# Buffer placement for the residual rows in the output tail of the MLP down-projection

A Trainium2 kernel in Tile, reviewed for correctness before it was run.

## The reference

~~~python
import math
import jax
import jax.numpy as jnp
from jax import lax
import numpy as np
D_MODEL = 1024
BATCH = 1
SEQ = 1024
DEPTH = 1
HYENA_WIDTH = D_MODEL // 2
ATTN_WIDTH = D_MODEL - HYENA_WIDTH
ATTN_HEAD_DIM = 64
ATTN_HEADS = ATTN_WIDTH // (2 * ATTN_HEAD_DIM)
IN_WIDTH = 3 * HYENA_WIDTH + 3 * ATTN_WIDTH
FILTER_EMB_DIM = 33
FILTER_ORDER = 64
FILTER_TARGET = 1e-2
FILTER_FAST_DECAY_PCT = 0.3
FILTER_SLOW_DECAY_PCT = 1.5
D_FF = 4 * D_MODEL
ROPE_THETA = 10000.0
Q_BLOCK = 128
NORM_EPS = 1e-6
SUBLN_EPS = 1e-5
kernel_name = 'hybrid_hyena_diffattn_encoder_block'
F32 = jnp.float32
def rms_norm(x, gain, eps=NORM_EPS):
    xf = x.astype(F32)
    y = xf * lax.rsqrt(jnp.mean(xf * xf, axis=-1, keepdims=True) + eps)
    return (y * gain.astype(F32)).astype(x.dtype)
def short_conv_centred(u, w, b):
    L = u.shape[1]
    up = jnp.pad(u, ((0, 0), (1, 1), (0, 0)))
    return up[:, 0:L] * w[0] + up[:, 1:L + 1] * w[1] + up[:, 2:L + 2] * w[2] + b
def hyena_positional_features(L):
    bands = (FILTER_EMB_DIM - 1) // 2
    t = jnp.linspace(0.0, 1.0, L, dtype=F32)[:, None]
    w = (2.0 * math.pi / L) * jnp.arange(L, dtype=F32)[:, None]
    f = jnp.linspace(1e-4, bands - 1, bands, dtype=F32)[None, :]
    fw = f * w
    return jnp.concatenate([t, jnp.cos(fw), -jnp.sin(fw)], axis=-1)
def hyena_decay_window(L):
    t = jnp.linspace(0.0, 1.0, L, dtype=F32)[:, None]
    max_decay = math.log(FILTER_TARGET) / FILTER_FAST_DECAY_PCT
    min_decay = math.log(FILTER_TARGET) / FILTER_SLOW_DECAY_PCT
    deltas = jnp.linspace(min_decay, max_decay, HYENA_WIDTH, dtype=F32)[None, :]
    return jnp.exp(-t * jnp.abs(deltas))
def implicit_filters(z, decay, w1, b1, w2, b2, w3, b3, w4, freq):
    freq = freq.astype(F32)
    h = jnp.sin(freq * (z @ w1.astype(F32) + b1.astype(F32)))
    h = jnp.sin(freq * (h @ w2.astype(F32) + b2.astype(F32)))
    h = jnp.sin(freq * (h @ w3.astype(F32) + b3.astype(F32)))
    h = (h @ w4.astype(F32)).reshape(z.shape[0], 2, HYENA_WIDTH)
    h = h * decay[:, None, :]
    return h[:, 0], h[:, 1]
def fft_conv(u, h):
    L = u.shape[1]
    n = 2 * L
    uf = jnp.fft.rfft(u, n=n, axis=1)
    hf = jnp.fft.rfft(h, n=n, axis=0)
    return jnp.fft.irfft(uf * hf[None], n=n, axis=1)[:, :L]
def bidirectional_long_conv(u, h_fwd, h_bwd, bias):
    u32 = u.astype(F32)
    y_fwd = fft_conv(u32, h_fwd)
    y_bwd = jnp.flip(fft_conv(jnp.flip(u32, axis=1), h_bwd), axis=1)
    return y_fwd + y_bwd + u32 * bias.astype(F32)
def hyena_mixer(u, conv_w, conv_b, h_fwd, h_bwd, filt_bias):
    u = short_conv_centred(u, conv_w, conv_b)
    x0, x1, v = jnp.split(u, 3, axis=-1)
    y = bidirectional_long_conv(v * x1, h_fwd, h_bwd, filt_bias)
    return (y * x0.astype(F32)).astype(u.dtype)
def rope_tables(L):
    inv = ROPE_THETA ** (-jnp.arange(0, ATTN_HEAD_DIM, 2, dtype=F32) / ATTN_HEAD_DIM)
    ang = jnp.arange(L, dtype=F32)[:, None] * inv[None, :]
    ang = jnp.concatenate([ang, ang], axis=-1)
    return jnp.cos(ang), jnp.sin(ang)
def apply_rope(x, cos, sin):
    x = x.astype(F32)
    x1, x2 = jnp.split(x, 2, axis=-1)
    rot = jnp.concatenate([-x2, x1], axis=-1)
    return x * cos[None, :, None, None, :] + rot * sin[None, :, None, None, :]
def differential_attention(q, k, v, lam):
    B, S = q.shape[0], q.shape[1]
    nb = S // Q_BLOCK
    qb = q.reshape(B, nb, Q_BLOCK, ATTN_HEADS, 2, ATTN_HEAD_DIM).transpose(1, 0, 3, 4, 2, 5)
    kt = k.transpose(0, 2, 3, 1, 4)
    vt = v.astype(F32).transpose(0, 2, 1, 3)
    def block(q_blk):
        s = jnp.einsum('bhcqd,bhcsd->bhcqs', q_blk, kt)
        p = jax.nn.softmax(s, axis=-1)
        w = p[:, :, 0] - lam * p[:, :, 1]
        return jnp.einsum('bhqs,bhse->bhqe', w, vt)
    o = lax.map(block, qb)
    return o.transpose(1, 0, 3, 2, 4).reshape(B, S, ATTN_HEADS, 2 * ATTN_HEAD_DIM)
def setup_inputs(seed: int = 0) -> dict:
    key = jax.random.key(seed)
    ks = jax.random.split(key, 32)
    def nrm(k, shape, std):
        return std * jax.random.normal(k, shape, F32)
    def gain(k, n):
        return 1.0 + nrm(k, (DEPTH, n), 0.01)
    return {
        'x': jax.random.normal(ks[0], (BATCH, SEQ, D_MODEL), F32),
        'attn_pre_gain': gain(ks[1], D_MODEL),
        'attn_post_gain': gain(ks[2], D_MODEL),
        'w_in': nrm(ks[3], (DEPTH, D_MODEL, IN_WIDTH), D_MODEL ** -0.5),
        'conv_w': nrm(ks[4], (DEPTH, 3, 3 * HYENA_WIDTH), 3 ** -0.5),
        'conv_b': nrm(ks[5], (DEPTH, 3 * HYENA_WIDTH), 0.02),
        'filt_w1': nrm(ks[6], (DEPTH, FILTER_EMB_DIM, FILTER_ORDER), FILTER_EMB_DIM ** -0.5),
        'filt_b1': nrm(ks[7], (DEPTH, FILTER_ORDER), 0.1),
        'filt_w2': nrm(ks[8], (DEPTH, FILTER_ORDER, FILTER_ORDER), FILTER_ORDER ** -0.5),
        'filt_b2': nrm(ks[9], (DEPTH, FILTER_ORDER), 0.1),
        'filt_w3': nrm(ks[10], (DEPTH, FILTER_ORDER, FILTER_ORDER), FILTER_ORDER ** -0.5),
        'filt_b3': nrm(ks[11], (DEPTH, FILTER_ORDER), 0.1),
        'filt_w4': nrm(ks[12], (DEPTH, FILTER_ORDER, 2 * HYENA_WIDTH), 0.02),
        'filt_freq': 1.0 + nrm(ks[13], (DEPTH, FILTER_ORDER), 0.01),
        'filt_bias': nrm(ks[14], (DEPTH, HYENA_WIDTH), 1.0),
        'lam_q1': nrm(ks[15], (DEPTH, ATTN_HEAD_DIM), 0.1),
        'lam_k1': nrm(ks[16], (DEPTH, ATTN_HEAD_DIM), 0.1),
        'lam_q2': nrm(ks[17], (DEPTH, ATTN_HEAD_DIM), 0.1),
        'lam_k2': nrm(ks[18], (DEPTH, ATTN_HEAD_DIM), 0.1),
        'subln_gain': gain(ks[19], 2 * ATTN_HEAD_DIM),
        'w_out': nrm(ks[20], (DEPTH, HYENA_WIDTH + ATTN_WIDTH, D_MODEL), (HYENA_WIDTH + ATTN_WIDTH) ** -0.5),
        'mlp_pre_gain': gain(ks[21], D_MODEL),
        'mlp_post_gain': gain(ks[22], D_MODEL),
        'w_up': nrm(ks[23], (DEPTH, D_MODEL, D_FF), D_MODEL ** -0.5),
        'w_down': nrm(ks[24], (DEPTH, D_FF, D_MODEL), D_FF ** -0.5),
    }
def reference(x, attn_pre_gain, attn_post_gain, w_in, conv_w, conv_b, filt_w1, filt_b1, filt_w2, filt_b2,
              filt_w3, filt_b3, filt_w4, filt_freq, filt_bias, lam_q1, lam_k1, lam_q2, lam_k2, subln_gain,
              w_out, mlp_pre_gain, mlp_post_gain, w_up, w_down):
    B, S, _ = x.shape
    z = hyena_positional_features(S)
    decay = hyena_decay_window(S)
    cos, sin = rope_tables(S)
    scale = ATTN_HEAD_DIM ** -0.5
    for l in range(DEPTH):
        h = rms_norm(x, attn_pre_gain[l])
        proj = h @ w_in[l]
        u_hy = proj[..., :3 * HYENA_WIDTH]
        q, k, v = jnp.split(proj[..., 3 * HYENA_WIDTH:], 3, axis=-1)
        h_fwd, h_bwd = implicit_filters(z, decay, filt_w1[l], filt_b1[l], filt_w2[l], filt_b2[l],
                                        filt_w3[l], filt_b3[l], filt_w4[l], filt_freq[l])
        y_hy = hyena_mixer(u_hy, conv_w[l], conv_b[l], h_fwd, h_bwd, filt_bias[l])
        q = apply_rope(q.reshape(B, S, ATTN_HEADS, 2, ATTN_HEAD_DIM), cos, sin) * scale
        k = apply_rope(k.reshape(B, S, ATTN_HEADS, 2, ATTN_HEAD_DIM), cos, sin)
        v = v.reshape(B, S, ATTN_HEADS, 2 * ATTN_HEAD_DIM)
        lam_init = 0.8 - 0.6 * math.exp(-0.3 * l)
        lam = (jnp.exp(jnp.sum(lam_q1[l].astype(F32) * lam_k1[l].astype(F32)))
               - jnp.exp(jnp.sum(lam_q2[l].astype(F32) * lam_k2[l].astype(F32))) + lam_init)
        o = differential_attention(q, k, v, lam)
        o = rms_norm(o, subln_gain[l], SUBLN_EPS) * (1.0 - lam_init)
        y_attn = o.reshape(B, S, ATTN_WIDTH).astype(x.dtype)
        mix = jnp.concatenate([y_hy, y_attn], axis=-1) @ w_out[l]
        x = x + rms_norm(mix, attn_post_gain[l])
        h = rms_norm(x, mlp_pre_gain[l])
        y = jnp.square(jax.nn.relu(h @ w_up[l])) @ w_down[l]
        x = x + rms_norm(y, mlp_post_gain[l])
    return x
_first_inputs = setup_inputs
def setup_inputs(seed=0):
    import zlib
    import numpy as np
    out = dict(_first_inputs(seed))
    spreads = {}
    factors = {'attn_pre_gain': 10.722,
     'attn_post_gain': 38.949,
     'filt_freq': 8.0,
     'lam_k1': 21.609,
     'lam_k2': 37.626,
     'subln_gain': 64.0,
     'mlp_pre_gain': 52.516,
     'mlp_post_gain': 61.947,
     'conv_b': 5.595,
     'lam_q1': 5.043,
     'lam_q2': 3.303}
    for name, (base, spread) in spreads.items():
        noise = np.random.default_rng([zlib.crc32(name.encode()), seed]).standard_normal(out[name].shape)
        drawn = base * np.exp(spread * noise) if base else spread * noise
        out[name] = jnp.asarray(drawn.astype(out[name].dtype))
    for name, factor in factors.items():
        out[name] = (out[name] * factor).astype(out[name].dtype)
    return out
_narrow_inputs = setup_inputs
def setup_inputs(seed=0):
    out = dict(_narrow_inputs(seed))
    wider = {'attn_post_gain': 5.67,
     'lam_k2': 12.0,
     'subln_gain': 12.0,
     'mlp_pre_gain': 6.35,
     'mlp_post_gain': 7.49}
    for name, times in wider.items():
        mean = out[name].mean()
        out[name] = (mean + times * (out[name] - mean)).astype(out[name].dtype)
    return out
_drawn_inputs = setup_inputs
def setup_inputs(seed=0):
    import zlib
    import numpy as np
    out = dict(_drawn_inputs(seed))
    spreads = {}
    factors = {'lam_k2': 8.0, 'subln_gain': 8.0, 'conv_b': 2.673}
    for name, (base, spread) in spreads.items():
        noise = np.random.default_rng([zlib.crc32(name.encode()), seed]).standard_normal(out[name].shape)
        drawn = base * np.exp(spread * noise) if base else spread * noise
        out[name] = jnp.asarray(drawn.astype(out[name].dtype))
    for name, factor in factors.items():
        out[name] = (out[name] * factor).astype(out[name].dtype)
    return out
~~~

## The kernel before

This version deadlocked:

~~~text
DeadlockException: Deadlock detected!
Tile xo6_10663 (needed by I-10664, InstDMACopy from kernel.py::1317) is waiting for a slot of tag 'W' of pool 'S' (bufs=6); all of that tag's slots are held by xo0_10405, xo1_10431, xo2_10457, xo3_10482, xo4_10614, xo5_10638.
Tile so7_10681 (needed by I-10685, InstActivation from kernel.py::1319) is waiting for a slot of tag 'sq' of pool 'sm' (bufs=4); all of that tag's slots are held by so0_10404, so2_10456, so4_10613, so6_10662.
If the tiles on a line above must be live at the same time, raise bufs= for their tag or give some of them another tag.
  line 1571, in kernel: with tile.TileContext(nc, schedule_with_timeline_sim=True) as tc:
~~~

Parts that the change does not touch are left out, as marked.

~~~python
import math
import concourse.bass as bass
import concourse.tile as tile
from concourse import mybir
from concourse.masks import make_identity
from concourse._compat import with_exitstack
F32 = mybir.dt.float32
F32R = mybir.dt.float32r
I32 = mybir.dt.int32
AF = mybir.ActivationFunctionType
ALU = mybir.AluOpType
AX = mybir.AxisListType
PSUM = bass.MemoryType.PSUM
P = 128
D = 1024
L = 1024
KT = D // P
HW = 512
NH = 4
DH = 64
NF = 32
EPS = 1e-6
SUB_EPS = 1e-5
ORDER = (4, 8, "mlp", 5, 9, "s0", 6, 10, "s1", 7, 11)
LAG = 2
LAG2 = 4
CONV_LAG = 8.0
EHS = "PV"
EWG = ("VPPVVVVVV", "PPVVVVVVV")
EWU = ("V" * 9, "V" * 9)
EUV = "VPVPVPVV"
ELV = "PP"
EIV = "PPP"
EYC = "AP"
EWO = "PP"
EWL = "AV"
WL = 5
PSTEP = (11, 12, 15, 16, 19, 20, 23, 24)
VSTEP = (0, 1, 2, 3, 4, 5, 6, 7)
WSTEP = (25, 26, 27, 28, 29, 31, 32, 33)
NB = (1, 3)
LAGW = 2
SPL = (2, 1)
LDI = 3
STK = 3
TAIL = ((0, 0, (0, 1)), (1, 0, (2, 3)), (2, 0, (4, 5)), (3, 0, (6,)), (4, 1, (0, 1, 2, 3)), (5, 0, (7,)), (5, 1, (4, 5, 6, 7)))
LASTCUT = ((0, 512), (512, 256), (768, 256))
ET = mybir.EngineType
MAN = {ET.PE, ET.DVE, ET.Activation}
HALF = math.sqrt(0.5)
LAM_INIT = 0.8 - 0.6 * math.exp(0.0)
MAGIC = 12582912.0
PI_LO = 3.1415925
# ... lines 54 to 57 left out
def encoder_block(ctx, tc, a, out):
# ... lines 59 to 61 left out
    V = nc.vector
    G = nc.gpsimd
    cp = ctx.enter_context(tc.tile_pool(name="cp", bufs=1))
    sm = ctx.enter_context(tc.tile_pool(name="sm", bufs=4))
    S = ctx.enter_context(tc.tile_pool(name="S", bufs=1))
    ps = ctx.enter_context(tc.tile_pool(name="ps", bufs=1, space=PSUM))
    turn = [0]
    NBUF = {"A": 32, "B": 12, "W": 6, "T": 8, "U": 6}
    def slot(tag, shape, dt, name):
        return S.tile(shape, dt, tag=tag, bufs=NBUF[tag], name=name)
    def bank(name, tag=None):
# ... lines 73 to 75 left out
        return ps.tile([P, 512], F32, tag=tag, bufs=2 if tag == "t" else 1, name=name)
    def bank2(name):
        return ps.tile([P, 1024], F32, tag="b2", bufs=2, name=name)
    def f32(t):
        return t.bitcast(F32)
    def rsqrt(v, n, name):
        r = sm.tile([P, n], F32, tag=f"rs_r{n}", bufs=2, name=name + "_r")
        h = sm.tile([P, n], F32, tag=f"rs_h{n}", bufs=2, name=name + "_h")
        t = sm.tile([P, n], F32, tag=f"rs_t{n}", bufs=2, name=name + "_t")
# ... lines 85 to 96 left out
    def mean_rstd(ssq, n, name):
        v = sm.tile([P, n], F32, tag="rs_v", name=name + "_v")
        r = sm.tile([P, n], F32, tag="rs_r", name=name + "_r")
        t = sm.tile([P, n], F32, tag="rs_t", name=name + "_t")
# ... lines 101 to 117 left out
    eps_t = cp.tile([P, 1], F32, name="eps_t")
    V.memset(eps_t, EPS)
    warm = cp.tile([P, 1], F32, name="warm")
    act(out=warm, in_=eps_t, func=AF.Sqrt)
    ident = cp.tile([P, P], F32, name="ident")
    make_identity(nc, ident)
    ones = cp.tile([P, 1], F32, name="ones")
# ... lines 125 to 145 left out
    cols = cp.tile([P, 64], F32, name="cols")
    sub8 = cp.tile([P, 1], F32, name="sub8")
    gcols = cp.tile([P, 8], F32, name="gcols")
# ... lines 149 to 207 left out
    ssq = cp.tile([P, 8], F32, name="ssq")
# ... lines 209 to 286 left out
    SLOT = [((0, 2, 1, 3)[j % 4], j // 4) for j in range(8)]
# ... lines 288 to 290 left out
    RE, IM = slice(0, 256), slice(256, 512)
    ADD, SUB, MUL = ALU.add, ALU.subtract, ALU.mult
# ... lines 293 to 364 left out
    def filter_mlp():
# ... lines 366 to 394 left out
        ws = [cp.tile([P, 2, HW], F32R, tag=f"gb{s + 1}", name=f"ws{s}") for s in range(2)]
        rounded("A", ws[0], wsd)
        less("P", ws[1], wsd, ws[0])
        hs = [sm.tile([P, 512], F32R, tag="gr", bufs=2, name=f"h3{g}") for g in range(2)]
# ... lines 399 to 443 left out
    def conv_unit(hf, uv):
        c0, nm = hf * 256, f"u{hf}"
        bk, cp_ = {}, {}
        def fetch(j, copy=None):
# ... lines 448 to 450 left out
            if copy:
                cp_[j] = sm.tile([P, 512], F32, tag="gr", bufs=2, name=f"{copy}{j}{nm}")
# ... lines 453 to 594 left out
    rope = [cp.tile([P, L], F32, tag=f"gb{i + 1}", name=f"rope{i}") for i in range(2)]
# ... lines 596 to 725 left out
    def inverse_split(j, hf):
# ... lines 727 to 738 left out
        else:
            sm_, df_ = (IM, RE) if j == 1 else (RE, IM)
            sd = sm.tile([P, 512], F32, tag="gr", bufs=2, name=f"sd{j}{hf}")
# ... lines 742 to 776 left out
    lsum = cp.tile([P, 2], F32, name="lsum")
# ... lines 778 to 781 left out
    lexp = cp.tile([P, 2], F32, name="lexp")
    act(out=lexp, in_=lsum, func=AF.Exp)
    nlam = cp.tile([P, 1], F32, name="nlam")
# ... lines 785 to 799 left out
    def score(n):
        hd, qt = divmod(n, 8)
        nm = f"{hd}_{qt}"
        if qt == 0:
            soft[hd, "r0"] = sm.tile([P, 8], F32, tag="r0s", name=f"r0s{hd}")
        soft["m", n] = sm.tile([P, 2], F32, tag="nmax", name="nm" + nm)
        soft["r", n] = sm.tile([P, 2], F32, tag="r1", name="r1" + nm)
# ... lines 807 to 842 left out
    def values(n):
        h, i = divmod(n, 4)
        hd = h // 2
        if i == 0:
            soft["ov", h] = bank(f"o{h}", "o")
            if h % 2 == 0:
                soft["ss", hd] = sm.tile([P, 8], F32, tag="oss", name=f"oss{hd}")
# ... lines 850 to 862 left out
    def norm_scale(hd, hfs):
        n, c0 = 4 * len(hfs), 4 * hfs[0]
        v = sm.tile([P, n], F32, tag=f"rs_v{n}", bufs=2, name=f"vsl{hd}{c0}")
# ... lines 866 to 892 left out
    def out_weights(k, eng):
# ... lines 894 to 896 left out
        for h_ in range(2):
            sl = slice(h_ * 512, h_ * 512 + 512)
            raw = sm.tile([P, 512], F32, tag="gr", bufs=2, name=f"wo_raw{k}{h_}")
# ... lines 900 to 904 left out
    NQ = 8 * NH
# ... lines 906 to 1014 left out
    gb1 = cp.tile([P, D], F32, tag="gb1", name="gb1")
    nc.sync.dma_start(out=gb1, in_=a["attn_post_gain"].broadcast_to([P, D]))
    gb2 = cp.tile([P, D], F32, tag="gb2", name="gb2")
    nc.sync.dma_start(out=gb2, in_=a["mlp_pre_gain"].broadcast_to([P, D]))
    SINGLE = ("tt", "ox")
# ... lines 1020 to 1022 left out
    def post_load(i):
        xt = slot("T", [P, D], F32, f"xr{i}")
        nc.sync.dma_start(out=xt, in_=xv[i])
        res[i] = (xt, slot("B", [P, D], F32, f"mt{i}"), sm.tile([P, 2], F32, tag="sq", name=f"sq{i}"))
    def post_square(i):
        xt, t, sq = res[i]
        junk = sm.tile([P, D], mybir.dt.bfloat16, tag="gr", bufs=2, name=f"ms{i}")
# ... lines 1030 to 1053 left out
    XB = {}
    XF = {}
# ... lines 1056 to 1060 left out
    def norm2_split(i):
# ... lines 1062 to 1074 left out
        b12 = sm.tile([P, 512], F32, tag="gr", bufs=2, name=f"b12{i}")
# ... lines 1076 to 1098 left out
    NP = NF // 2
    EARLY = 6
    gd = [tc.dram_tile([P, L], F32, name=f"gu{f}") for f in range(NF)]
    SG = 8
    gsd = {p: tc.dram_tile([P, 3, 512], F32, name=f"gs{p}") for p in range(SG, NP)}
    XOF = {1: "B11", 2: "B21", 3: "B22", 4: "T4", 5: "T1", 6: "T2", 7: "T3"}
    WOF = {1: "A11", 2: "A12", 3: "S4", 4: "A22", 5: "S1", 6: "S2", 7: "S3"}
    WTAG = {"A11": "W", "A12": "W", "A22": "W", "S1": "B", "S2": "B", "S3": "B", "S4": "T"}
# ... lines 1107 to 1115 left out
                less(eng, lo, raw[:, 4 * z:4 * z + 4, :], hi)
                wp[p, n] = hi, lo
            return
        hi, lo = col_split_as(raw, f"wu{p}", tag, [P, KT, P], eng)
        for n, z in (("A11", 0), ("A12", 1)):
            wp[p, n] = hi[:, 4 * z:4 * z + 4, :], lo[:, 4 * z:4 * z + 4, :]
    def up_raws(p):
        uraw[p] = []
        for z in range(2):
            raw = slot("U", [P, 4, 256], F32, f"wur{p}{z}")
            nc.sync.dma_start(out=raw, in_=a["w_up"][0].rearrange("(k p) n -> p k n", p=P)[:, 4 * z:4 * z + 4, p * 256:p * 256 + 256])
            uraw[p].append(raw)
    def block(p, n):
        return uraw[p][int(n[2]) - 1][:, :, (int(n[1]) - 1) * P:int(n[1]) * P]
    def piece(p, n):
        t = slot("W" if n == "S4" and p < 2 else WTAG[n], [P, 2, 4, P], F32R, f"w{n}_{p}")
        wp[p, n] = t[:, 0], t[:, 1]
        return t
    def direct(p, n, eng="V"):
        piece(p, n)
        hi, lo = wp[p, n]
        act(out=hi, in_=block(p, n), func=AF.Copy)
        less(eng, lo, block(p, n), hi)
    OVER = {"S1": "A22", "S3": "A21", "S2": "A11", "S4": "A12"}
    def sums(p, eng="V"):
        e = G if eng == "P" else V
        a11, a12, a21, a22 = (block(p, n) for n in ("A11", "A12", "A21", "A22"))
        e.tensor_tensor(out=a22, in0=a21, in1=a22, op=ADD)
        e.tensor_tensor(out=a21, in0=a11, in1=a21, op=SUB)
        e.tensor_tensor(out=a11, in0=a22, in1=a11, op=SUB)
        e.tensor_tensor(out=a12, in0=a12, in1=a11, op=SUB)
    def split(p, n, eng="V"):
        piece(p, n)
        hi, lo = wp[p, n]
        act(out=hi, in_=block(p, OVER[n]), func=AF.Copy)
        less(eng, lo, block(p, OVER[n]), hi)
    def product(p, m, out):
        w, x = wp[p, WOF[m]], XB[XOF[m]]
        for k in range(4):
            for n, (s_, o) in enumerate(((0, 0), (0, 1), (1, 0))):
                mm(out=out, lhsT=w[s_][:, k, :], rhs=x[o][k],
                   start=(m in (1, 2, 5) and k == 0 and n == 0), stop=(k == 3 and n == 2), skip_group_check=m in (3, 4, 6, 7))
    def squared(c):
        V.scalar_tensor_tensor(out=c, in0=c, scalar=0.0, in1=c, op0=ALU.max, op1=ALU.mult)
    def store(f, t, h=None):
        sl = slice(0, L) if h is None else slice(512 * h, 512 * h + 512)
        nc.gpsimd.dma_start(out=gd[f][:, sl], in_=t)
    def xbank(p):
        if p in (4, 5):
            if p not in xb2:
                xb2[p] = bank(f"ux{p}", "t")
            return xb2[p]
        q, half = (p % 2, p // 2) if p < 4 else (p, 0)
        if q not in xb2:
            xb2[q] = bank2(f"ux{q}")
        return xb2[q][:, 512 * half:512 * half + 512]
    def early_sum(p):
        if p >= 4:
            if p not in early:
                early[p] = sm.tile([P, 512], F32, tag="gr", bufs=2, name=f"gc{p}")
            return early[p]
        if p // 2 not in early:
            early[p // 2] = cp.tile([P, 2, 512], F32, tag=f"gb{p // 2 + 1}", name=f"gc{p // 2}")
        return early[p // 2][:, p % 2, :]
    def rows1(p):
        if p not in gts:
            gts[p] = [slot("U", [P, 2, 512], F32, f"ga{p}"), None]
        return gts[p][0]
    def rows2(p):
        if gts[p][1] is None:
            gts[p][1] = cp.tile([P, 2, 512], F32, tag=f"gb{p % 2 + 1}", name=f"gb_{p}")
        return gts[p][1]
    def m1(p):
        product(p, 1, xbank(p))
        c = early_sum(p) if p < EARLY else rows1(p)[:, 0, :]
        act(out=c, in_=xbank(p), func=AF.Copy)
    def m2(p):
        y = bank(f"uy{p}", "ox"[p % 2] if p < EARLY else "t")
        product(p, 2, y)
        c = early_sum(p) if p < EARLY else rows1(p)[:, 0, :]
        V.tensor_tensor(out=c, in0=y, in1=c, op=ADD)
        squared(c)
        if p < EARLY:
            store(2 * p, c, 0)
    def m6(p):
        product(p, 6, xbank(p))
        act(out=rows1(p)[:, 1, :], in_=xbank(p), func=AF.Copy)
    def m5(p):
        bx[p] = bank(f"uz{p}", "ox"[p % 2])
        product(p, 5, bx[p])
    def m7(p):
        product(p, 7, xbank(p))
        c = rows2(p)[:, 1, :]
        act(out=c, in_=xbank(p), func=AF.Copy)
        V.tensor_tensor(out=c, in0=bx[p], in1=c, op=ADD)
        squared(c)
    def m4(p):
        product(p, 4, xbank(p))
        c = rows2(p)[:, 0, :]
        act(out=c, in_=xbank(p), func=AF.Relu)
        V.tensor_tensor(out=c, in0=xbank(p), in1=c, op=MUL)
        store(2 * p + 1, rows2(p).rearrange("p h n -> p (h n)"))
    def m3(p):
        product(p, 3, bx[p])
        c = rows1(p)[:, 1, :]
        V.tensor_tensor(out=c, in0=bx[p], in1=c, op=ADD)
        squared(c)
        if p < EARLY:
            store(2 * p, c, 1)
        elif p < SG:
            store(2 * p, rows1(p).rearrange("p h n -> p (h n)"))
    def row_sums(p):
        if p < SG:
            return
        (a11, a21), (a12, a22) = ([t[:, h, :] for h in range(2)] for t in (rows1(p), rows2(p)))
        gs = slot("B", [P, 2, 512], F32, f"gs{p}")
        g4 = slot("B", [P, 512], F32, f"g4{p}")
        V.tensor_tensor(out=gs[:, 0, :], in0=a21, in1=a22, op=ADD)
        V.tensor_tensor(out=a21, in0=a11, in1=a21, op=SUB)
        V.tensor_tensor(out=gs[:, 1, :], in0=gs[:, 0, :], in1=a11, op=SUB)
        V.tensor_tensor(out=g4, in0=a12, in1=gs[:, 1, :], op=SUB)
        store(2 * p, rows1(p).rearrange("p h n -> p (h n)"))
        nc.gpsimd.dma_start(out=gsd[p][:, 0:2, :], in_=gs)
        nc.gpsimd.dma_start(out=gsd[p][:, 2, :], in_=g4)
    PC = 4
    NCH = NP // PC
    SEQ = [(c, m) for c in range(NCH) for m in ((1, 2, 6, 5, 3, 7, 4) if c == NCH - 1 else (1, 2, 6, 5, 7, 3, 4))]
    DOF = {1: ("A11", "B11"), 2: ("A12", "B21"), 3: ("S4", "B22"), 4: ("A22", "T4"), 5: ("S1", "T1"), 6: ("S2", "T2"), 7: ("S3", "T3")}
    SUMS = {0: (("S1", "A21", ADD, "A22", None), ("S2", "S1", SUB, "A11", None),
                ("T1", "B12", SUB, "B11", "B11"), ("T2", "B22", SUB, "T1", None)),
            1: (("S4", "A12", SUB, "S2", "A12"),),
            2: (("S3", "A11", SUB, "A21", "A21"), ("T3", "B22", SUB, "B12", "B12")),
            3: (("T4", "B21", SUB, "T2", "B21"),)}
    ACC = {1: "C11", 2: "C11", 6: "C12", 3: "C12", 5: "C22", 7: "C22", 4: "C21"}
    blk, dp, acc, dbank = {}, {}, {}, {}
    def down_raws(p, z):
        far = z == 1 and p % PC >= 2
        g = slot("B" if far else "U", [P, 2, 512], F32, f"dg{p}{z}")
        nc.sync.dma_start(out=g.rearrange("p h n -> p (h n)"), in_=gd[2 * p + z])
        w = slot("B" if far else "W", [P, 2, 512], F32, f"dw{p}{z}")
        nc.sync.dma_start(out=w.rearrange("p h n -> p (h n)"), in_=a["w_down"][0, (2 * p + z) * P:(2 * p + z + 1) * P, :])
        for h in range(2):
            blk[p, "S3" if (z, h) == (0, 1) and p >= SG else f"A{h + 1}{z + 1}"] = g[:, h, :]
            blk[p, f"B{z + 1}{h + 1}"] = w[:, h, :]
    def load_sums(p, ns):
        if p >= SG:
            for n in ns:
                nm = ("S1", "S2", "S4")[n]
                t = blk[p, nm] = slot("A", [P, 512], F32, f"d{nm}{p}")
                nc.sync.dma_start(out=t, in_=gsd[p][:, n, :])
    def down_sums(p, n):
        for to, x, op, y, over in SUMS.get(n, ()):
            if to[0] == "S" and p >= SG:
                continue
            out_ = blk[p, over] if over else slot("A", [P, 512], F32, f"d{to}{p}")
            V.tensor_tensor(out=out_, in0=blk[p, x], in1=blk[p, y], op=op)
            blk[p, to] = out_
    def down_split(p, m):
        for nm, tag in zip(DOF[m], "TB"):
            t = slot(tag, [P, 2, 512], F32R, f"dp{nm}{p}")
            dp[p, nm] = t[:, 0, :], t[:, 1, :]
            act(out=t[:, 0, :], in_=blk[p, nm], func=AF.Copy)
            less("V", t[:, 1, :], blk[p, nm], t[:, 0, :])
    def down_bank(c, m, tp):
        if m in (1, 4, 6, 7):
            if (c, "x", tp) not in dbank:
                dbank[c, "x", tp] = bank(f"dx{c}{tp}", "ttox"[tp])
            return dbank[c, "x", tp]
        k = "y" if m == 2 else "z"
        if (c, k, tp % 2) not in dbank:
            dbank[c, k, tp % 2] = bank2(f"d{k}{c}{tp % 2}")
        return dbank[c, k, tp % 2][:, 512 * (tp // 2):512 * (tp // 2) + 512]
    def down_mm(c, m, j, tp):
        p = PC * c + j
        g, w = (dp[p, n] for n in DOF[m])
        for n, (s_, o) in enumerate(((0, 0), (0, 1), (1, 0))):
            mm(out=down_bank(c, m, tp), lhsT=g[s_][:, tp * P:tp * P + P], rhs=w[o],
               start=(m in (1, 2, 5) and j == 0 and n == 0), stop=(j == PC - 1 and n == 2), skip_group_check=m in (3, 4, 6, 7))
    def down_out(c, m, tp):
        nm = ACC[m]
        first = (nm, tp) not in acc
        if first:
            acc[nm, tp] = slot("A", [P, 512], F32, f"ya{nm}{tp}")
        y = acc[nm, tp]
        if first:
            nc.scalar.copy(out=y, in_=down_bank(c, m, tp))
        else:
            V.tensor_tensor(out=y, in0=down_bank(c, m, tp), in1=y, op=ADD)
        if c == NCH - 1 and m in (3, 7, 4):
            squares.append((tp + (0 if m == 3 else 4), int(nm[2]) - 1, y))
    GROUP = {0: (0, 1), 1: (0, 1), 2: (2, 3), 3: (2, 3), 4: (4, 5), 5: (4, 5), 6: (6,), 7: (7,)}
    sqs, xfin, done = {}, {}, {}
    squares, gains = [], []
    def square_halves():
        while squares:
            i, mh, y = squares.pop(0)
            g = GROUP[i]
            if g not in sqs:
                sqs[g] = sm.tile([P, 2, 2], F32, tag="sq", name=f"so{i}")
            if i not in xfin:
                xfin[i] = slot("W", [P, D], F32, f"xo{i}")
                nc.sync.dma_start(out=xfin[i], in_=x1_dram[i])
            junk = sm.tile([P, 512], F32, tag="gr", bufs=2, name=f"os_{i}{mh}")
            act(out=junk, in_=y, func=AF.Square, accum_out=sqs[g][:, mh, i - g[0]:i - g[0] + 1])
            gains.append((i, mh, y))
    def gain_halves():
        while gains:
            i, mh, y = gains.pop(0)
            V.tensor_tensor(out=y, in0=y, in1=gb3[:, mh * 512:mh * 512 + 512], op=MUL)
            done[i, mh] = y
    def rows_out(g):
        n, sq = len(g), sqs[g]
        V.tensor_tensor(out=sq[:, 0, 0:n], in0=sq[:, 0, 0:n], in1=sq[:, 1, 0:n], op=ADD)
        r = mean_rstd(sq[:, 0, 0:n], n, f"on{g[0]}")
        for z, i in enumerate(g):
            for h in range(2):
                s2 = slice(h * 512, h * 512 + 512)
                V.scalar_tensor_tensor(out=xfin[i][:, s2], in0=done[i, h], scalar=r[:, z:z + 1], in1=xfin[i][:, s2], op0=MUL, op1=ADD)
                nc.sync.dma_start(out=ov[i][:, s2], in_=xfin[i][:, s2])
    with tc.manual_schedule(engines=MAN | {ET.Pool}):
        fr = {}
        for i in range(8):
            post_load(i)
            if i not in mixed:
                out_product(i, range(KT))
            if i == 4:
                fr[0] = first_weights(0, "B")
            if i == 6:
                fr[1] = first_weights(1, "B")
            if i == 7:
                for p in (2, 3):
                    fr[p] = first_weights(p, "W")
                fr[4] = first_weights(4, "B")
                up_raws(0)
                fr[5] = first_weights(5, "B")
                first_split(1, fr[1], "A")
            back = range(2) if i == 2 else (i - 1,) if i > 2 else ()
            for b in back:
                norm2_t(b)
            post_square(i)
            if i == 7:
                norm2_split(6)
            post_norm(i)
            if i < 7:
                for b in back:
                    norm2_split(b)
            if i == 5:
                first_split(0, fr[0], "B")
        up_raws(1)
        m1(0)
        first_split(2, fr[2], "W", "V")
        m2(0)
        m1(1)
        norm2_t(7)
        norm2_split(7)
        m2(1)
        first_split(3, fr[3], "W", "V")
        m1(2)
        x_second()
        m2(2)
        first_split(4, fr[4], "B", "V")
        x_split("T1")
        m1(3)
        m2(3)
        first_split(5, fr[5], "B", "V")
        m1(4)
        direct(0, "A22")
        sums(0)
        split(0, "S1")
        m2(4)
        x_split("T2")
        m1(5)
        split(0, "S2")
        m2(5)
        x_split("T3")
        split(0, "S3")
        m5(0)
        direct(1, "A22")
        sums(1)
        m6(0)
        split(1, "S1")
        split(1, "S2")
        x_split("B22")
        split(1, "S3")
        split(0, "S4")
        up_raws(2)
        m7(0)
        m5(1)
        x_fourth()
        m6(1)
        m3(0)
        x_split("T4")
        direct(2, "A22")
        sums(2)
        split(2, "S1")
        m7(1)
        split(2, "S2")
        split(1, "S4")
        up_raws(3)
        m4(0)
        for p in range(2, EARLY):
            m5(p)
            split(p, "S3")
            if p + 1 == EARLY:
                direct(p + 1, "A11")
                direct(p + 1, "A12")
            direct(p + 1, "A22")
            sums(p + 1)
            m6(p)
            if p + 1 < EARLY:
                split(p + 1, "S1")
            m3(p - 1)
            split(p, "S4")
            up_raws(p + 2)
            m7(p)
            if p + 1 < EARLY:
                split(p + 1, "S2")
            m4(p - 1)
        for p in range(EARLY, NP):
            more = p + 1 < NP
            if more and p > EARLY:
                up_raws(p + 1)
            m1(p)
            if not more:
                for z in range(2):
                    for j in range(PC):
                        down_raws(j, z)
            split(p, "S2")
            if p < NP - 1:
                m4(p - 1)
                split(p, "S1")
                m2(p)
            else:
                split(p, "S1")
                m2(p)
                m4(p - 1)
            split(p, "S3")
            m3(p - 1)
            row_sums(p - 1)
            split(p, "S4")
            m6(p)
            if more:
                direct(p + 1, "A11")
            else:
                down_split(0, 1)
            m5(p)
            if more:
                direct(p + 1, "A12")
            else:
                down_split(1, 1)
            m7(p)
            if more:
                direct(p + 1, "A22")
                sums(p + 1)
        down_split(2, 1)
        m3(NP - 1)
        down_split(3, 1)
        m4(NP - 1)
        row_sums(NP - 1)
    gb3 = cp.tile([P, D], F32, tag="gb1", name="gb3")
    nc.sync.dma_start(out=gb3, in_=a["mlp_post_gain"].broadcast_to([P, D]))
    with tc.manual_schedule(engines=MAN):
        for n, (c, m) in enumerate(SEQ):
            idx = n % 7
            wide = c == NCH - 1 and idx >= 3
            for j in range(PC):
                if wide:
                    for j2 in range(PC):
                        down_mm(c, m, j2, j)
                else:
                    for tp in range(4):
                        down_mm(c, m, j, tp)
                if n + 1 < len(SEQ):
                    c2, m2_ = SEQ[n + 1]
                    down_split(PC * c2 + j, m2_)
                    down_sums(PC * c + j, idx)
                    if c + 1 < NCH and idx in (3, 5):
                        down_raws(PC * c + PC + j, (idx - 3) // 2)
                        if idx == 5:
                            load_sums(PC * c + PC + j, (0, 1))
                    if idx == 0:
                        load_sums(PC * c + j, (2,))
                if wide:
                    if m == 5:
                        squares.append((j, 0, acc["C11", j]))
                    square_halves()
                    down_out(c, m, j)
                    gain_halves()
                    if m == 4 and j < 3:
                        rows_out(((0, 1), (2, 3), (4, 5))[j])
            if not wide:
                for tp in range(4):
                    down_out(c, m, tp)
        square_halves()
        rows_out((6,))
        gain_halves()
        rows_out((7,))
def _round12(x):
    import numpy as np
    u = np.ascontiguousarray(x, np.float32).view(np.uint32).astype(np.uint64)
    u = (u + 0x7FF + ((u >> 12) & 1)) & ~np.uint64(0xFFF)
# ... lines 1517 to 1555 left out
_INS = ["x", "attn_pre_gain", "attn_post_gain", "w_in", "conv_w", "conv_b", "filt_w1", "filt_b1", "filt_w2", "filt_b2",
        "filt_w3", "filt_b3", "filt_w4", "filt_freq", "filt_bias", "lam_q1", "lam_k1", "lam_q2", "lam_k2", "subln_gain",
        "w_out", "mlp_pre_gain", "mlp_post_gain", "w_up", "w_down"]
def kernel(**inputs):
# ... lines 1560 to 1566 left out
    for name, v in host.items():
        arrays[f"in_{name}_dram"] = v
        args[name] = nc.dram_tensor(f"in_{name}_dram", v.shape, mybir.dt.from_np(v.dtype), kind="ExternalInput").ap()
    out = nc.dram_tensor("out_0_dram", (1, L, D), F32, kind="ExternalOutput").ap()
# ... lines 1571 to 1575 left out
~~~

## The change

The tail of the down-projection loads each residual row block `xo{i}` from `x1_dram` while the last products finish, so that normalisation and the residual add can follow at once. The change spreads these eight row tiles over two tags. Blocks 0 to 3 stay in `W`, and blocks 4 to 7 move to `U`, whose six slots are no longer needed by the `gd` loads. Each block then has a slot without waiting for an earlier block to be written out.

~~~diff
--- before.py
+++ after.py
@@ -1312,9 +1312,9 @@
             g = GROUP[i]
             if g not in sqs:
                 sqs[g] = sm.tile([P, 2, 2], F32, tag="sq", name=f"so{i}")
             if i not in xfin:
-                xfin[i] = slot("W", [P, D], F32, f"xo{i}")
+                xfin[i] = slot("WU"[i // 4], [P, D], F32, f"xo{i}")
                 nc.sync.dma_start(out=xfin[i], in_=x1_dram[i])
             junk = sm.tile([P, 512], F32, tag="gr", bufs=2, name=f"os_{i}{mh}")
             act(out=junk, in_=y, func=AF.Square, accum_out=sqs[g][:, mh, i - g[0]:i - g[0] + 1])
             gains.append((i, mh, y))
~~~

## The check

The check is the build for the chip, then a run in the instruction-level simulator with its race detector on. The run must end, and the outputs must be finite and agree with the reference within bounds. The ways it can end:

A. it passes
B. a data race: two accesses to the same memory (SBUF, PSUM or DRAM) that nothing orders, a PSUM bank conflict among them
C. a semaphore race: a wait that different increments can meet, or an increment or clear that is not ordered with a wait and can change what the wait sees
D. deadlock or hang: instructions wait on each other for ever, whether the build finds the cycle, the simulator stops, or the run times out
E. NaN or inf turns up in an output or on the way
F. wrong values: finite, but they differ from the reference by more than the check allows
G. a read of memory that was never written or still holds another tile's data, or an access out of bounds
H. the build refuses the kernel: no space, an operand or instruction that the hardware rules do not allow, or a check of the builder such as low-precision accumulation
I. the chip stops the program with an error

## The review, before the run

The edit alters only the tag of `xfin[i]`. The earlier report named two waits, `xo6` on `W` and `so7` on `sq`, so each needs tracing.

**Slots of `W` and `U`.** `slot("WU"[i // 4], ...)` puts `xo0` to `xo3` in `W` and `xo4` to `xo7` in `U`, each tag with 6 buffers.
- A `[P, D]` F32 tile is 4096 bytes per partition, the same as the `[P, 2, 512]` and `[P, 4, 256]` tiles of these tags, so space does not grow.
- The last chunk's `dg`/`dw` tiles take 4 + 2 slots of each tag.
- The z = 0 tiles are last read by the m = 7 splits, issued during m = 3. The z = 1 tiles are last read by the m = 4 splits, issued during m = 7.
- `xo4` is first needed at m = 7, j = 1, when four `U` slots are already free. The `xo6` wait is gone.

**Order of the engines.** The last section runs under `tc.manual_schedule(engines=MAN)`, with PE, DVE and Activation in `MAN`. DVE and Activation therefore keep code order. The loads on `nc.sync` are not held to it.

**Slots of `sq`.** `sqs[g] = sm.tile([P, 2, 2], F32, tag="sq", ...)` has the pool's 4 buffers. `GROUP` has five distinct groups: (0,1), (2,3), (4,5), (6,) and (7,). The last chunk runs m = 1, 2, 6, 5, 3, 7, 4.
- m = 5: `square_halves()` handles rows 0 to 3 and makes `so0` and `so2`.
- m = 3: rows 0 to 2 get their second half. Row 3's is handled at m = 7, j = 0.
- m = 7: j = 1 makes `so4`, j = 2 uses it for row 5, and j = 3 makes `so6`. Then `down_out` queues (7, 1).
- m = 4, j = 0: `square_halves()` pops (7, 1) and needs `so7`, the fifth tile.

At that point no `rows_out` has been issued. The first is `rows_out((0, 1))`, later in the same trip, after `down_out` and `gain_halves()`.

**The cycle.**
1. The Activation Square of (7, 1) writes `so7` through `accum_out` and needs a slot of `sq`.
2. The slots belong to `so0`, `so2`, `so4` and `so6`. `so0` is freed only after DVE's reads in `rows_out((0, 1))` and its `mean_rstd`.
3. Ahead of those on DVE stands `gain_halves()`, which issues `V.tensor_tensor(out=y, in0=y, ...)` for (7, 1) in place.
4. That multiply overwrites the `y` which the Square must first read, so it waits for the Square.

Square waits for the slot, the slot for `rows_out`, `rows_out` for the gain, and the gain for the Square. Nothing here involves `xfin`. The old report's second line named exactly these four holders. The `xo6` wait was a consequence: that load would have received a slot after `rows_out((0, 1))`, and no DVE or Activation instruction before that point reads `xo6`.

**Other points.**
- `sq` slots from `post_load` (`sq0` to `sq7`) are released long before the tail, so they neither help nor hurt.
- `junk` uses tag `gr` with two buffers and has no later reader, so it recycles.
- `gb3` reuses tag `gb1` after `rows2`, and Tile orders that.
- Each `xo` load is ordered against its residual add and store by tile dependencies. No race appears.
- The arithmetic is untouched. Each row gets both square halves before its `rows_out`; row 7's second is drained by the final `square_halves()`.

The least trusted place is `tag="sq"` with four buffers for five live groups. Five buffers, or issuing `rows_out((0, 1))` before row 7's square, would break the cycle.

Chances: A 3%, B 0.5%, C 0.5%, D 94%, E 0.3%, F 0.7%, G 0.3%, H 0.5%, I 0.2%.

Forecast: D.

## The result

The version deadlocked.

~~~text
DeadlockException: Deadlock detected!
Tile so7_10681 (needed by I-10685, InstActivation from kernel.py::1319) is waiting for a slot of tag 'sq' of pool 'sm' (bufs=4); all of that tag's slots are held by so0_10404, so2_10456, so4_10613, so6_10662.
If the tiles on a line above must be live at the same time, raise bufs= for their tag or give some of them another tag.
  line 1571, in kernel: with tile.TileContext(nc, schedule_with_timeline_sim=True) as tc:
~~~

## The repair

A later version passed the same check. Against the failing version:

~~~diff
--- before.py
+++ after.py
@@ -1305,19 +1305,19 @@
             squares.append((tp + (0 if m == 3 else 4), int(nm[2]) - 1, y))
     GROUP = {0: (0, 1), 1: (0, 1), 2: (2, 3), 3: (2, 3), 4: (4, 5), 5: (4, 5), 6: (6,), 7: (7,)}
     sqs, xfin, done = {}, {}, {}
     squares, gains = [], []
     def square_halves():
         while squares:
             i, mh, y = squares.pop(0)
             g = GROUP[i]
             if g not in sqs:
-                sqs[g] = sm.tile([P, 2, 2], F32, tag="sq", name=f"so{i}")
+                sqs[g] = sqs[(6,)][:, :, 1:2] if i == 7 else sm.tile([P, 2, 2], F32, tag="sq", name=f"so{i}")
             if i not in xfin:
                 xfin[i] = slot("WU"[i // 4], [P, D], F32, f"xo{i}")
                 nc.sync.dma_start(out=xfin[i], in_=x1_dram[i])
             junk = sm.tile([P, 512], F32, tag="gr", bufs=2, name=f"os_{i}{mh}")
             act(out=junk, in_=y, func=AF.Square, accum_out=sqs[g][:, mh, i - g[0]:i - g[0] + 1])
             gains.append((i, mh, y))
     def gain_halves():
         while gains:
             i, mh, y = gains.pop(0)
@@ -1495,25 +1495,24 @@
                             load_sums(PC * c + PC + j, (0, 1))
                     if idx == 0:
                         load_sums(PC * c + j, (2,))
                 if wide:
                     if m == 5:
                         squares.append((j, 0, acc["C11", j]))
                     square_halves()
                     down_out(c, m, j)
                     gain_halves()
-                    if m == 4 and j < 3:
-                        rows_out(((0, 1), (2, 3), (4, 5))[j])
+                    if m == 4:
+                        rows_out(((0, 1), (2, 3), (4, 5), (6,))[j])
             if not wide:
                 for tp in range(4):
                     down_out(c, m, tp)
         square_halves()
-        rows_out((6,))
         gain_halves()
         rows_out((7,))
 def _round12(x):
     import numpy as np
     u = np.ascontiguousarray(x, np.float32).view(np.uint32).astype(np.uint64)
     u = (u + 0x7FF + ((u >> 12) & 1)) & ~np.uint64(0xFFF)
     return u.astype(np.uint32).view(np.float32)
 def _constants():
     import numpy as np
~~~

## Which parts matter

Each of these was run through the same check:

- only the part of the repair at lines 1314 to 1314 (from `sqs[g] = sm.tile([P, 2, 2], F32, tag="sq", name=f"so{i}")`) of the failing version: passed the check
- only the part of the repair at lines 1504 to 1505 (from `if m == 4 and j < 3:`) of the failing version: deadlocked, as before
- only the part of the repair at lines 1510 to 1510 (from `rows_out((6,))`) of the failing version: deadlocked, as before

## Why

**The fault.** Five statistics tiles share a tag with four slots, and the first one is released too late. The lines are `sqs[g] = sm.tile([P, 2, 2], F32, tag="sq", name=f"so{i}")`, in a pool with `bufs=4`, and the order `square_halves()`, `down_out(c, m, j)`, `gain_halves()`, `rows_out(...)` inside a wide trip. `GROUP` holds five distinct groups, so five tiles are made.

**Counting the trips.** The last chunk runs m = 1, 2, 6, 5, 3, 7, 4, and the last four are wide.
- m = 5 appends `(j, 0, ...)` and squares it at once. `so0` is made at j = 0 and `so2` at j = 2.
- m = 3 queues the second halves of rows 0 to 3. No new group appears.
- m = 7 queues rows 4 to 7, each squared one trip later. `so4` is made at j = 1 and `so6` at j = 3.
- m = 4, j = 0 pops row 7, queued by the last trip of m = 7, and asks for `so7`, the fifth tile.

**Code order.** The holders `so0`, `so2`, `so4` and `so6` are all first written before that trip. Inside it come the Square of row 7, the `down_out` add, the gain multiply of row 7, and then `rows_out((0, 1))`. That last call is the first `rows_out` of the kernel and contains the last reads of `so0`.

**Who waits for whom.**
1. The Square on Activation waits for a slot of `sq`.
2. The earliest slot to come free is that of `so0`, after `rows_out((0, 1))` on DVE.
3. On DVE the multiply `V.tensor_tensor(out=y, in0=y, ...)` stands ahead of it, and DVE is in `MAN`.
4. The multiply overwrites the `y` that the Square has yet to read, so it waits for the Square.

The message names this wait: `so7` is needed by an `InstActivation` at line 1319, the Square, and the slots are held by those four tiles.

**The attempted change.** Moving rows 4 to 7 to `U` removed the `xo6` line from the message. It left the `sq` line as it was, because `xfin` has no part in this cycle.

**The repair.** Line 1314 is the cure. For row 7 it takes `sqs[(6,)][:, :, 1:2]`, a view of the `so6` tile. Group (6,) uses only column 0 of its two columns, so column 1 is free. `i - g[0]` is 0 for row 7, so both halves land in that column and `rows_out((7,))` reads it there. Four tiles now fit four slots, and the Square never waits for a fifth. The demand itself is gone, so the check is not merely silenced. This line alone passed.

The other two edits move `rows_out((6,))` from after the loop into the trip m = 4, j = 3. Each alone deadlocked as before, since both places lie behind the blocked Square in code order. They are not needed for the cure. The two together without line 1314 were not run.

**Not settled.** No run keeps all eight `xo` tiles in `W` with `sq` repaired. Whether the `W` wait would have deadlocked by itself is therefore unknown. Five buffers for `sq`, or an earlier `rows_out((0, 1))`, were not run. That `manual_schedule` keeps code order on the engines listed is read from its name and its `engines=` argument, and the result agrees with it.

## On a chip

The build refuses the kernel, so no program reaches a chip. If the same order and the same waits were emitted by hand, Activation and DVE would wait on each other for ever; the Trainium skill's page "Debugging Trainium Hangs" names unsatisfiable dependencies or semaphore waits as a cause of kernel hangs. That case was not run.

## The review in hindsight

The review was right. The deciding step was to count `GROUP` against the four buffers of `sq` and place each tile in a trip, ending with "needs `so7`, the fifth tile" before any `rows_out`. It then closed the loop through the in-place gain multiply, where a bare count of five over four would have left open whether a slot comes free in time.

One claim was argued but not tested by a run: "The `xo6` wait was a consequence". The result shows only that the `sq` wait survives without the `xo6` wait. The review argues that no DVE or Activation instruction before `rows_out((0, 1))` reads `xo6`. It also states that the loads on `nc.sync` are not held to code order, which the claim needs, since the load of `xo6` precedes in code order the stores that release `xo0`. The cures it named, five buffers or an earlier `rows_out((0, 1))`, were not run; the run that passed alone gives row 7 a spare column of `so6`.

## What to carry to other kernels

When a deadlock report has several lines, trace each tag separately: here, giving one tag's tiles more room left the other line unchanged. Count the live tiles of a tag against its `bufs`, then place the last reader of the oldest tile in the engine's code order relative to the first write of the extra tile. An in-place update between the two can close the cycle, because it must wait for the blocked reader. A spare column in a tile that is already live can take the place of a new slot.
